# A change to a kernel

A Trainium2 kernel in raw Bass. Each change is traced through the code before it is run; then its result is given, and at the end why.

## The inputs

From the reference program:

~~~python
D_MODEL = 1024
BATCH = 1
SEQ = 128
DEPTH = 2
DEC_BATCH = 1
DEC_SEQ = 256
PAST_LEN = 128
GRID_W = 64
CHUNK = 128
Q_BLOCK = 128
EPS = 1e-6
H_SSD = 8
P_SSD = 64
D_SSD = H_SSD * P_SSD
G_SSD = 2
N_SSD = 64
CONV_W = 5
CONV_DIM = D_SSD + 2 * G_SSD * N_SSD
SSD_PROJ = D_SSD + CONV_DIM + 2 * H_SSD
H_RET = 4
DK_RET = 64
DV_RET = 64
D_RET = H_RET * DV_RET
RET_PROJ = 2 * H_RET * DK_RET + 2 * H_RET * DV_RET
H_MLA = 4
Q_RANK = 256
KV_RANK = 128
NOPE_DIM = 64
ROPE_DIM = 32
V_DIM = 64
D_MLA = H_MLA * V_DIM
MLA_PROJ = Q_RANK + KV_RANK + ROPE_DIM
ROPE_BASE = 10000.0
D_MIX = D_SSD + D_RET + D_MLA
D_IN = SSD_PROJ + RET_PROJ + MLA_PROJ
D_FF = -(-8 * D_MODEL // (3 * 256)) * 256
kernel_name = 'hybrid_ssd_retention_mla_diffusion_step'
~~~

The reference program's inputs, by name, type and shape:

~~~text
x_prompt: float32 [1, 128, 1024]
x_sample: float32 [1, 256, 1024]
c: float32 [1, 1024]
state_ssd: float32 [1, 2, 2, 8, 64, 64]
state_ret: float32 [1, 2, 2, 4, 64, 64]
cache_mla_ckv: float32 [1, 2, 128, 128]
cache_mla_krope: float32 [1, 2, 128, 32]
c_ctx: float32 [1024]
w_ada: float32 [2, 1024, 6144]
b_ada: float32 [2, 6144]
norm1_w: float32 [2, 1024]
w_in: float32 [2, 1024, 2736]
ssd_conv_w: float32 [2, 5, 768]
ssd_conv_b: float32 [2, 768]
ssd_dt_bias: float32 [2, 2, 8]
ssd_A_log: float32 [2, 2, 8]
ssd_D: float32 [2, 8]
ssd_norm_w: float32 [2, 512]
ret_decay_logit: float32 [2, 2, 4]
ret_gn_w: float32 [2, 256]
mla_q_norm_w: float32 [2, 256]
mla_w_uq: float32 [2, 256, 384]
mla_kv_norm_w: float32 [2, 128]
mla_w_ukv: float32 [2, 128, 512]
w_out: float32 [2, 1024, 1024]
norm2_w: float32 [2, 1024]
ffn_w1: float32 [2, 1024, 5632]
ffn_w2: float32 [2, 2816, 1024]
final_norm_w: float32 [1024]
~~~

## The kernel

This version passes the check below. Parts that the changes do not touch are left out, as marked.

~~~python
from contextlib import ExitStack
import numpy as np
import concourse.bass as bass
from concourse import mybir
F32 = mybir.dt.float32
F32R = mybir.dt.float32r
ALU = mybir.AluOpType
ACT = mybir.ActivationFunctionType
AX_X = mybir.AxisListType.X
P = 128
D = 1024
KD = D // P
DEPTH = 2
CTX, LAT = 128, 256
T = CTX + LAT
NCH = T // P
EPS = 1e-6
HS, HSG, NS = 8, 4, 64
HR, HM = 4, 4
RANKQ, RANKKV, ROPE, NOPE = 256, 128, 32, 64
DFF = 2816
KF = DFF // P
KH2 = KF // 2
SCALE = float(NOPE + ROPE) ** -0.5
CONVW = 5
PADT = T + 8
CONVT = T + 4
CS = (0, 132, 260)
LATC = CS[1]
BLK = KD * 2 * P
N_WIN, N_WOUT, N_F1, N_F2 = 12, 4, KF, 2 * KD
KW2 = KD // 2
F2BLK = KH2 * P
NB = N_WIN + N_WOUT + N_F1 + N_F2
PART_TILES = 8
TURNS = 5
CW = 32
ADA_BESIDE = {1: (0, 1), 2: (2, 3), 3: (4, 5), 4: (6, 7)}
def ada_order():
    turns = [(0, 1)]
    for layer in range(DEPTH):
        first = 6 * layer
        turns += [(first + 2,), (first + 3, first + 4)] + [(p,) for p in range(first + 5, min(first + 8, 6 * DEPTH))]
    return [(p, k) for turn in turns for k in range(KD) for p in turn]
assert DEPTH == 2
def columns(*widths):
    return np.concatenate([[0], np.cumsum(widths)]).tolist()
# ... lines 48 to 51 left out
U_RQ, U_RK, U_RV, U_MQ, U_CKV, U_KR, U_Z, U_G = 0, 2, 4, 6, 8, 9, 10, 14
KR0 = NOPE
DVE_STEPS = 68
RSTD = 6
ATT = [(c, h) for c in range(NCH) for h in range(HM)]
NATT = len(ATT)
def program(nc, x_d, const_d, small_d, win_d, wdt_d, wout_d, wf1_d, wf2_d, wada_d, y_d, sssd_d, sret_d, ckv_d, kr_d):
    with ExitStack() as ctx:
        def sb(name, shape, dt=F32, stack=ctx):
            return stack.enter_context(nc.sbuf_tensor(name, shape, dt))
        def sem(name):
            return ctx.enter_context(nc.semaphore(name))
        stage_in0 = sem("stage_in0")
# ... lines 65 to 72 left out
        w_hi = sem("w_hi")
        w_split = sem("w_split")
        w_used = sem("w_used")
        ada_used = sem("ada_used")
# ... lines 77 to 92 left out
        rstd_ready = sem("rstd_ready")
        xn_ready = sem("xn_ready")
        h_whole = sem("h_whole")
        h_hi_ready = sem("h_hi_ready")
        h_ready = sem("h_ready")
        u_ready = sem("u_ready")
        conv_ready = sem("conv_ready")
        v_ready = sem("v_ready")
        dt_taken = sem("dt_taken")
        dt_tr = sem("dt_tr")
        abs_ready = sem("abs_ready")
        exps_ready = sem("exps_ready")
        loga_ready = sem("loga_ready")
        cum_ps = sem("cum_ps")
        cum_ready = sem("cum_ready")
        tedt_ready = sem("tedt_ready")
        tr_ps = sem("tr_ps")
        tr_ready = sem("tr_ready")
        vte_ready = sem("vte_ready")
# ... lines 112 to 142 left out
        krot_ps = sem("krot_ps")
# ... lines 144 to 168 left out
        hid_lo_ready = sem("hid_lo_ready")
        y_ready = sem("y_ready")
        dve_step = sem("dve_step")
        stored = sem("stored")
        stage_in, ada_in = (stage_in0, stage_in1), (ada_in0, ada_in1, ada_in2, ada_in3)
        x = sb("x", [P, KD, T])
        h_hi, h_lo = sb("h_hi", [P, KD, T], F32R), sb("h_lo", [P, KD, T], F32R)
        stage = sb("stage", [P, 2, BLK])
        whi, wlo = sb("whi", [P, 2, BLK], F32R), sb("wlo", [P, 2, BLK], F32R)
        dthi, dtlo = sb("dthi", [P, P], F32R), sb("dtlo", [P, P], F32R)
        adas = sb("adas", [P, 4, BLK // 2])
        small = sb("small", [P, SMALLW])
        const = sb("const", [P, CONSTW])
        cond = sb("cond", [P, KD, CW])
        adac = sb("adac", [P, 512])
        mod = sb("mod", [P, DEPTH * 48, 2])
        modl = sb("modl", [P, 48, 2])
        nv, ny, nt = (sb(n, [P, 2, T]) for n in ("nv", "ny", "nt"))
        upad = sb("upad", [P, 6, PADT])
        ps = ctx.enter_context(nc.psum_tensor("ps", [P, 8, 512], F32))
# ... lines 189 to 192 left out
            adaf = sb("adaf", [P, 3, 4, D], F32, region)
        with ExitStack() as region:
# ... lines 195 to 202 left out
            tedt = sb("tedt", [P, 2, NCH, HS], F32, region)
            cd = sb("cd", [P, 2, HSG], F32, region)
            hs = sb("hs", [P, 2, 256], F32, region)
            hr = sb("hr", [P, 2, 2, 64], F32, region)
            sout = sb("sout", [P, 2, 256], F32, region)
            rout = sb("rout", [P, 2, 2, 64], F32, region)
            att = sb("att", [P, 4, NATT], F32, region)
            ter = sb("ter", [P, 2, HR], F32, region)
            cdr = sb("cdr", [P, 4], F32, region)
            with ExitStack() as part:
                v = sb("v", [P, 6, CONVT], F32, part)
                xt = sb("xt", [P, NCH, 512], F32, part)
                vd = sb("vd", [P, 2, 512], F32, part)
                ew = sb("ew", [P, 2, HSG, P], F32, part)
                stm = sb("stm", [P, 2, 2, P], F32, part)
                with ExitStack() as edge:
                    ec = sb("ec", [P, 2, HSG, P], F32, edge)
                gsq = sb("gsq", [P, 4, T], F32, part)
                vte = [a[:, d].rearrange("p h i -> p (h i)") for a in (ew,) for d in range(2)] + [vd[:, d] for d in range(2)]
# ... lines 222 to 239 left out
        def cc(k, n=P):
            return const[:, k:k + n]
        def sc(k, n=1):
            return small[:, k:k + n]
        def spread(ap, n, shape):
            return ap.unsqueeze(len(shape)).to_broadcast([P, *shape[1:], n])
        def over(ap, n):
            return ap.unsqueeze(1).to_broadcast([ap.shape[0], n, ap.shape[1]])
        ident, ones = cc(K_ID), cc(K_ONE)
        tri = (cc(K_U), cc(K_L))
        after = (cc(K_SL), cc(K_SU))
        eps = cc(K_EPS, 1)
        STATE_JOBS = ((0, 0), (0, 1), (1, 0), (2, 1))
        def beside_ffn(L, j):
            i = nc.s_assert_within(j + L * 2 + (N_F1 // 2 - 4), 1, N_F1 // 2 - 2,
                                   skip_runtime_bounds_check_because="the last layer does one iteration")
            p = nc.s_assert_within(j + L * 6 + 5, 5, 6 * DEPTH - 1,
                                   skip_runtime_bounds_check_because="the last layer does one iteration")
            return i, p, j + L * TURNS + 3
        block = ctx.enter_context(nc.Block())
        @block.sync
        def _(sp):
            def load_ada(p, k, w=1):
                for half in range(w):
                    b = k * w + half
                    sp.wait_ge(ada_used, p * KD + b + 1)
                    sp.dma_start(adas[:, b % 4, :], wada_d[p * KD + b]).then_inc(ada_in[b % 4], 16)
            def load_w(L, n, j, dst, src):
                sp.wait_ge(w_split, L * NB + n + 1)
                sp.dma_start(dst, src).then_inc(stage_in[j], 16)
            sp.dma_start(const[:], const_d).then_inc(const_in, 16)
            sp.dma_start(x[:], x_d).then_inc(x_in, 16)
            with sp.Fori(0, DEPTH) as L:
                load_w(L, 0, 0, stage[:, 0, 0:P], wdt_d[L])
                load_w(L, 1, 1, stage[:, 1, :], win_d[L * (N_WIN - 1)])
                sp.wait_ge(rstd_ready, L * RSTD + 1)
                sp.dma_start(small[:], small_d[L]).then_inc(small_in, 16)
                for n in range(2, N_WIN):
                    load_w(L, n, n % 2, stage[:, n % 2, :], win_d[L * (N_WIN - 1) + (n - 1)])
                    for k in ADA_BESIDE.get(n - 1, ()):
                        load_ada(L * 6 + 2, k)
                    if n == 8:
                        sp.wait_ge(ssd_state, L * 2 + 1)
                        sp.dma_start(sssd_d[L], sout[:].rearrange("p a b -> p (a b)")).then_inc(stored, 16)
                for i in range(2):
                    load_w(L, N_WIN + i, i, stage[:, i, :], wout_d[L * N_WOUT + i])
                for k in range(KD):
                    load_ada(L * 6 + 3, k, 2)
                sp.wait_ge(ret_state, L * 4 + 2)
                sp.dma_start(sret_d[L], rout[:].rearrange("p a b c -> p (a b c)")).then_inc(stored, 16)
                sp.wait_ge(ck_ready, L * 3 + 3)
                sp.dma_start(ckv_d[L], ck[:, 0:CTX]).then_inc(stored, 16)
                sp.dma_start(kr_d[L], u[KR0:KR0 + ROPE, U_KR, 0:CTX]).then_inc(stored, 16)
                for i in range(2, N_WOUT):
                    load_w(L, N_WIN + i, i % 2, stage[:, i % 2, :], wout_d[L * N_WOUT + i])
                for j in range(2):
                    load_w(L, j + N_WIN + N_WOUT, j, stage[:, j, :], wf1_d[L * N_F1 + j])
                def load_up(i):
                    for j in range(2):
                        load_w(L, i * 2 + (j + N_WIN + N_WOUT), j, stage[:, j, :], wf1_d[L * N_F1 + i * 2 + j])
# ... lines 300 to 317 left out
        def _(pe):
            mm, tp = nc.tensor.matmul, nc.tensor.transpose
            def split_mm(out, lhs, rhs, k, n):
                (ah, al), (bh, bl) = lhs, rhs
                mm(out, ah, bh, start=(k == 0), stop=False)
                mm(out, ah, bl, start=False, stop=False)
                return mm(out, al, bh, start=False, stop=(k == n - 1))
            def wtile(j, t):
                return whi[:, j, t * P:(t + 1) * P], wlo[:, j, t * P:(t + 1) * P]
            def hk(k, a=0, b=T):
                return h_hi[:, k, a:b], h_lo[:, k, a:b]
            def w_ready(L, n):
                pe.wait_ge(w_split, L * NB + n + 3)
            def wide_block(L, n, j):
                w_ready(L, n)
                for s in range(2):
                    for k in range(KD):
                        last = split_mm(ps[:, 2 * j + s, 0:T], wtile(j, 2 * k + s), hk(k), k, KD)
                last.then_inc(w_used, 1)
            def ada_block(p, k, w=1, first=False):
                for half in range(w):
                    b = k * w + half
                    src = adaf[:, b // 4, b % 4] if first and b < 12 else adas[:, b % 4]
                    if not first:
                        pe.wait_ge(ada_in[b % 4], p * 32 + 16 * (b // 4) - 32)
                    elif b % 4 == 0:
                        pe.wait_ge(ada_in[b // 4], 16)
                    for j in range(4):
                        last = mm(ps[j * CW:(j + 1) * CW, 4, half * 256:half * 256 + 256], cond[:, k, :],
                                  src[:, j * 256:(j + 1) * 256], start=(b == 0), stop=(b == w * KD - 1))
                    last.then_inc(ada_used, 1)
            def ada_turn(turn, w=1, bank=4):
                pe.wait_ge(ada_out, turn + 1)
                for i in range(2 * w):
                    last = tp(ps[:, bank, i * P:(i + 1) * P], adac[:, i * P:(i + 1) * P], ident)
                last.then_inc(ada_tr, 1)
            def add_square(first, k, src=None):
                pe.wait_ge(sq_ready, first + (k + 1))
                return mm(ps[:, 7, 0:T], ones, sq[:, k, :] if src is None else src, start=(k == 0), stop=(k == KD - 1))
# ... lines 357 to 360 left out
            last.then_inc(ms_ready, 1)
            pe.wait_ge(cond_ready, 1)
            for k in range(KD):
                ada_block(0, k, 2, True)
            ada_turn(0, 2)
            with pe.Fori(0, DEPTH) as L:
                w_ready(L, 1)
                for k in range(KD):
                    pe.wait_ge(h_ready, L * 16 + k + 1)
                    last = split_mm(ps[0:16, 0, 0:T], (dthi[:, k * 16:k * 16 + 16], dtlo[:, k * 16:k * 16 + 16]),
                                    hk(k), k, KD)
                    if k == KD - 1:
                        last.then_inc(w_used, 1)
                    for s in range(2):
                        last = split_mm(ps[:, 2 + s, 0:T], wtile(1, 2 * k + s), hk(k), k, KD)
                last.then_inc(w_used, 1)
                def win_block(n):
                    if n == 2:
                        pe.wait_ge(dt_taken, L + 1)
                    if n >= 3:
                        pe.wait_ge(u_ready, L * (N_WIN - 1) + n - 2)
                    wide_block(L, n, n % 2)
                    for k in ADA_BESIDE.get(n, ()):
                        ada_block(L * 6 + 2, k)
                pe.wait_ge(mod_ready, L * TURNS + 2)
                for k in ADA_BESIDE[1]:
                    ada_block(L * 6 + 2, k)
                win_block(2)
                for c in range(NCH):
                    last = tp(ps[:, 5, c * 16:c * 16 + 16], nt[0:16, 0, c * P:c * P + P], const[0:16, K_ID:K_ID + 16])
                last.then_inc(dt_tr, 1)
# ... lines 392 to 404 left out
                def turn_values(c, bank):
                    for t in range(4):
                        last = tp(ps[:, bank, t * P:t * P + P], v[:, t, CS[c]:CS[c] + P], ident)
                    last.then_inc(tr_ps, 1)
# ... lines 409 to 424 left out
                for c in range(NCH):
                    for g in range(2):
# ... lines 427 to 430 left out
                        mm(ps[:, 7, 0:P], v[rows, 4, CS[c]:CS[c] + P], v[rows, 5, CS[c]:CS[c] + P],
                           start=True, stop=True).then_inc(score_ps, 1)
                        if q:
                            pe.wait_ge(seg_ready, L * 6 + q)
# ... lines 435 to 475 left out
                        last.then_inc(y_ps, 1)
                def mean_square(n, tiles):
                    pe.wait_ge(gsq_ready, L * 4 + n)
                    for m, src in enumerate(tiles):
                        last = mm(ps[:, 7, 0:T], ones, src, start=(m == 0), stop=(m == len(tiles) - 1))
                    last.then_inc(ms_ready, 1)
# ... lines 482 to 518 left out
                            for d in range(2):
                                if (c, d) in ((1, 0), (2, 1)):
                                    st = small[rows, C_H0R + d * 128 + m * 64:C_H0R + d * 128 + m * 64 + 64]
                                else:
                                    st = hr[rows, d, m, :]
                                last = mm(out, st, qr[rows, d, m, :], start=False, stop=(d == 1))
                    last.then_inc(ry_ps, 1)
                hrow = slice(0, NOPE + ROPE)
                perm = const[hrow, K_PERM:K_PERM + NOPE + ROPE]
                mm(ps[hrow, 5, 0:LAT], perm, u[hrow, U_KR, CTX:T], start=True, stop=True).then_inc(krot_ps, 1)
                pe.wait_ge(ry_taken, L + 1)
                for m in range(2):
                    last = mm(ps[:, m, 0:T], cc(K_BD), ry[:, m, :], start=True, stop=True)
                last.then_inc(mu_ps, 1)
                ada_block(L * 6 + 3, 5, 2)
                pe.wait_ge(qn_ready, L * 2 + 2)
                pe.wait_ge(rprob_ready, L * 3 + 3)
                for h in range(HM):
                    if h >= 2:
# ... lines 538 to 578 left out
                def wout_tile(half, m, bank):
                    n = N_WIN + 2 * half + m // 4
                    if m % 4 == 0:
                        w_ready(L, n)
                    for k in range(KW2):
                        last = split_mm(ps[:, bank, 0:T], wtile(n % 2, (m % 4) * KW2 + k), hk(half * KW2 + k), k, KW2)
                    last.then_inc(w_used if m % 4 == 3 else wo_ps, 1)
                def keys(c):
                    return (0, 1) if c == 0 else (CTX, 3)
                for i in range(NATT + 3):
                    if i == 2:
                        ada_turn(L * TURNS + 2, 2)
                    if i < NATT:
# ... lines 592 to 595 left out
                        mm(ps[:, i % 2, 0:nk * P], qh[0:96, h, c * P:c * P + P], kh[0:96, h, k0:k0 + nk * P],
                           start=True, stop=True).then_inc(s_ps, 1)
                    if 0 <= i - 2 < NATT:
                        a = i - 2
# ... lines 600 to 634 left out
                def ffn_up(i, j):
                    pe.wait_ge(hid_ready, L * N_F1 + i * 2 + (j + 1))
                    wide_block(L, i * 2 + (j + N_WIN + N_WOUT), j)
                pe.wait_ge(hid_ready, L * N_F1 + 1)
                w_ready(L, N_WIN + N_WOUT)
                for k in range(KD):
                    pe.wait_ge(h_ready, L * 16 + KD + k + 1)
                    for s in range(2):
                        last = split_mm(ps[:, s, 0:T], wtile(0, 2 * k + s), hk(k), k, KD)
                last.then_inc(w_used, 1)
                ffn_up(0, 1)
                with pe.Fori(1, L * 2 + (N_F1 // 2 - 4)) as i:
# ... lines 647 to 660 left out
                def ffn_down(i, m, first=False):
                    pe.wait_ge(x_ready, L * 24 + i * 2 + (2 * KD + m))
                    for j in range(2):
                        if first and j:
                            pe.wait_ge(hid_lo_ready, L * KF + KF)
                        w_ready(L, i * 4 + (2 * m + j + N_WIN + N_WOUT + N_F1))
                        for t in range(KH2):
                            k = j * KH2 + t
                            last = split_mm(ps[:, m, 0:T], wtile(j, t), (hid_hi[:, k, :], hid_lo[:, k, :]), k, KF)
                        last.then_inc(w_used, 1)
                def next_square(k, slot, start=False, stop=False):
                    pe.wait_ge(sq_ready, L * 16 + k + (2 * KD + 1))
                    mm(ps[:, 7, 0:T], ones, nv[:, slot, :], start=start, stop=stop)\
                        .then_inc(ms_ready if stop else sq_used, 1)
# ... lines 675 to 685 left out
        def _(act):
            f = nc.scalar.activation
            def split_hi(L, n, j, width=BLK):
                act.wait_ge(w_used, L * NB + n + 1)
                act.wait_ge(stage_in[j], in_stage(L, n))
                f(whi[:, j, 0:width], stage[:, j, 0:width], ACT.Copy).then_inc(w_hi, 1)
            def in_stage(L, n):
                if isinstance(n, tuple):
                    i, k = n
                    return L * (16 * NB // 2) + i * 16 + 16 * (k // 2 + 1)
                return L * (16 * NB // 2) + 16 * (n // 2 + 1)
            def split_hi_at(L, i, k, j, width=BLK):
                act.wait_ge(w_used, L * NB + i * 2 + (k + 1))
                act.wait_ge(stage_in[j], in_stage(L, (i, k)))
                f(whi[:, j, 0:width], stage[:, j, 0:width], ACT.Copy).then_inc(w_hi, 1)
            def rstd(val, src, width, inv):
                act.wait_ge(ms_ready, val)
                act.wait_ge(rstd_ready, val)
                y = ny[:, 0:width, :]
                f(y, src, ACT.Ln, bias=eps, scale=inv).then_inc(ln_ready, 1)
                act.wait_ge(ln_ready, val)
                f(y, y, ACT.Exp, scale=-0.5).then_inc(y0_ready, 1)
            def square(k):
                f(sq[:, k, :], x[:, k, :], ACT.Square).then_inc(sq_ready, 1)
            def modulate(L, half):
                a, b = (8, 0) if half == 0 else (32, 24)
                act.wait_ge(fact1 if half == 0 else fact2, L * 2 + 2)
                for k in range(KD):
                    act.wait_ge(xn_ready, L * 16 + (half * KD + k + 1))
                    for st, t0, t1 in ((1, CTX, T), (0, 0, CTX))[:1 + k % 2]:
                        f(sq[:, k, t0:t1], sq[:, k, t0:t1], ACT.Identity, bias=modl[:, b + k, st:st + 1],
                          scale=modl[:, a + k, st:st + 1]).then_inc(h_whole, 1)
                    act.wait_ge(h_whole, L * 32 + half * 16 + 2 * k + 2)
                    f(h_hi[:, k, :], sq[:, k, :], ACT.Copy).then_inc(h_hi_ready, 1)
                    if half == 1 and k == 3:
                        split_hi(L, N_WIN + 5, 1)
                    if half == 0 and k == 3:
                        act.wait_ge(stage_in[0], in_stage(L, 2))
                        f(whi[:, 0, :], stage[:, 0, :], ACT.Copy).then_inc(w_hi, 1)
            def ffn_tile(L, i, j, width):
                act.wait_ge(w_used, L * NB + i * 2 + (j + N_WIN + N_WOUT + 3))
                act.wait_ge(hid_ready, L * N_F1 + i * 2 + (j + 1))
                f(ny[:, j, :], ps[:, 2 * j, 0:T], ACT.Silu).then_inc(silu_ready, 1)
                split_hi_at(L, i, N_WIN + N_WOUT + j + 2, j, width)
                act.wait_ge(hid_ready, L * N_F1 + i * 2 + (j + 3))
                f(hid_hi[:, bass.ds(i * 2 + j, 1), :], nt[:, j:j + 1, :], ACT.Copy).then_inc(hid_hi_ready, 1)
            def mix_high(L, k, src):
                if k < 6:
                    act.wait_ge(mix_src, L * 6 + k + 1)
                f(h_hi[:, k, :], src, ACT.Copy).then_inc(mix_hi, 1)
            def use_exp_and_ln():
                nc.scalar.preload_act_table_set("natural_log_exp_and_others")
            for b in range(4):
                act.dma_start(adaf[:, b] if b < 3 else adas[:],
                              wada_d[4 * b:4 * b + 4].rearrange("b p n -> p b n")).then_inc(ada_in[b], 16)
            act.wait_ge(const_in, 16)
            act.wait_ge(zeroed, 2)
            f(cond[:, :, 0:2], cc(K_COND, 2 * KD).rearrange("p (k s) -> p k s", s=2), ACT.Silu).then_inc(cond_ready, 1)
            act.wait_ge(x_in, 16)
            for k in range(KD):
                square(k)
            use_exp_and_ln()
            with act.Fori(0, DEPTH) as L:
                act.wait_ge(w_used, L * NB + 1)
                act.wait_ge(stage_in[0], in_stage(L, 0))
                f(dthi[:], stage[:, 0, 0:P], ACT.Copy).then_inc(w_hi, 1)
                rstd(L * RSTD + 1, ps[:, 7:8, 0:T], 1, 1.0 / D)
                split_hi(L, 1, 1)
                modulate(L, 0)
                def silu_channels(t):
                    act.wait_ge(conv_ready, L * 6 + t + 1)
                    f(v[:, t, :], v[:, t, :], ACT.Silu, bias=sc(C_CB + t)).then_inc(v_ready, 1)
                def win_out(n):
                    act.wait_ge(w_used, L * NB + n + 3)
                    if n:
                        b = 2 * (n % 2)
                        if n <= 3:
                            f(upad[:, 2 * n - 2:2 * n, 2:2 + CTX], ps[:, b:b + 2, 0:CTX], ACT.Copy)
                            last = f(upad[:, 2 * n - 2:2 * n, LATC + 2:LATC + 2 + LAT], ps[:, b:b + 2, CTX:T], ACT.Copy)
                        elif n == 8:
                            f(u[:, U_CKV, :], ps[:, b, 0:T], ACT.Copy)
                            last = f(u[:, U_KR, :], ps[:, b + 1, 0:T], ACT.Copy)
                        else:
                            last = f(u[:, 2 * n - 8:2 * n - 6, :], ps[:, b:b + 2, 0:T], ACT.Copy)
                        last.then_inc(u_ready, 1)
                    if 0 < n < N_WIN - 1:
                        split_hi(L, n + 2, n % 2)
                win_out(0)
                f(expa[:], sc(C_ALOG, 16), ACT.Exp).then_inc(exps_ready, 1)
                win_out(1)
                win_out(2)
                act.wait_ge(abs_ready, L + 1)
                f(sps[:], spp[:], ACT.Exp, scale=-1.0).then_inc(exps_ready, 1)
                win_out(3)
                act.wait_ge(cum_ps, L + 1)
                f(cum[:].rearrange("p d c h -> p (d c h)"), ps[:, 5, 0:48], ACT.Copy).then_inc(cum_ready, 1)
                f(tedt[:].rearrange("p d c h -> p (d c h)"), ps[:, 5, 48:96], ACT.Exp).then_inc(cum_ready, 1)
                f(cd[:].rearrange("p d h -> p (d h)"), ps[:, 5, 96:104], ACT.Exp).then_inc(cum_ready, 1)
# ... lines 784 to 787 left out
                for c in range(2):
                    act.wait_ge(tr_ps, L * 4 + c + 1)
                    f(xt[:, c, :], ps[:, 6 + c, :], ACT.Copy).then_inc(tr_ready, 1)
                act.wait_ge(tr_ps, L * 4 + 3)
                f(bt[:].rearrange("p c n -> p (c n)"), ps[:, 5, P:P + T], ACT.Copy).then_inc(tr_ready, 1)
                act.wait_ge(tr_ps, L * 4 + 4)
                f(xt[:, 2, :], ps[:, 0, :], ACT.Copy).then_inc(tr_ready, 1)
                win_out(5)
                for c in range(NCH):
                    for g in range(2):
# ... lines 798 to 807 left out
                        if q == 5:
                            for cr in range(NCH):
                                act.wait_ge(kv_ps, L * 3 + cr + 1)
                                f(kvt[:, cr, :], ps[:, 5 + cr, :], ACT.Copy).then_inc(kv_ready, 1)
                        win_out(6 + q)
                        if q == 0:
# ... lines 814 to 827 left out
                rrow = slice(KR0, KR0 + ROPE)
                f(ck[:, P:2 * P], sc(C_CKV, P), ACT.Copy).then_inc(ck_ready, 1)
                f(kr[rrow, 0:CTX], u[rrow, U_KR, 0:CTX], ACT.Copy).then_inc(kr_ready, 1)
                f(kr[rrow, CTX:2 * P], small[rrow, C_KR:C_KR + P], ACT.Copy).then_inc(kr_ready, 1)
                split_hi(L, N_WIN + 1, 1)
                rstd(L * RSTD + 2, ps[:, 7:8, 0:T], 1, 1.0 / (HS * 64))
                f(gsq[:, 0:2, :], u[:, U_MQ:U_MQ + 2, :], ACT.Square).then_inc(gsq_ready, 1)
                f(gsq[:, 2, :], u[:, U_CKV, :], ACT.Square).then_inc(gsq_ready, 1)
                act.wait_ge(w_used, L * NB + N_WIN + 2)
                for k in range(4):
                    mix_high(L, k, u[:, U_Z + k, :])
                rstd(L * RSTD + 3, ps[:, 7:8, 0:T], 1, 1.0 / RANKQ)
                rstd(L * RSTD + 4, ps[:, 7:8, 0:T], 1, 1.0 / RANKKV)
                for h in range(HM):
                    act.wait_ge(q_ps, L * HM + h + 1)
                    f(qh[0:96, h, :], ps[0:96, 2 + h % 2, 0:T], ACT.Copy).then_inc(q_taken, 1)
                    if h == 1:
                        act.wait_ge(centred, L + 1)
                        f(ry2[:], ry[:], ACT.Square).then_inc(gsq_ready, 1)
                rstd(L * RSTD + 5, ps[:, 0:2, 0:T], 2, 1.0)
                for h in range(HM):
                    act.wait_ge(k_ps, L * HM + h + 1)
                    f(kh[0:64, h, :], ps[0:64, 2 + h % 2, 0:512], ACT.Copy).then_inc(k_ready, 1)
                for kt in range(4):
                    act.wait_ge(vm_ps, L * 4 + kt + 1)
                    f(vm[:, kt, :], ps[:, 2 if kt % 2 else 7, 0:256], ACT.Copy).then_inc(vm_ready, 1)
                for i in range(NATT + 2):
                    if i < NATT:
# ... lines 856 to 861 left out
                    if i >= 2:
# ... lines 863 to 865 left out
                        if a >= 2:
                            act.wait_ge(my_ps, L * NATT + a - 1)
                        f(pt[:, a % 2, 0:nk * P], ps[:, 2 + a % 2, 0:nk * P], ACT.Copy).then_inc(pt_ready, 1)
                    if i == 4:
                        for k in range(2):
# ... lines 871 to 892 left out
                def down_split(i, m):
                    for j in range(2):
                        k = 2 * m + j + N_WIN + N_WOUT + N_F1
                        act.wait_ge(w_used, L * NB + i * 4 + (k + 3))
                        act.wait_ge(stage_in[j], L * (16 * NB // 2) + i * 32 + 16 * (k // 2 + 2))
                        f(whi[:, j, 0:F2BLK], stage[:, j, 0:F2BLK], ACT.Copy).then_inc(w_hi, 1)
                def down_square(i, m, first=False):
                    act.wait_ge(x_ready, L * 24 + i * 2 + (m + 2 + 2 * KD))
                    if not first:
                        act.wait_ge(sq_used, L * (KD - 1) + i * 2 + (m - 1))
                    f(nv[:, m, :], x[:, bass.ds(i * 2 + m, 1), :].rearrange("p o t -> p (o t)"), ACT.Square)\
                        .then_inc(sq_ready, 1)
# ... lines 905 to 917 left out
        def _(dve):
            steps = [0]
            tt, ts, stt = nc.vector.tensor_tensor, nc.vector.tensor_scalar, nc.vector.scalar_tensor_tensor
            def step(L, ins):
                steps[0] += 1
                ins.then_inc(dve_step, 1)
                dve.wait_ge(dve_step, (0 if L is None else L * DVE_STEPS) + steps[0])
            def split_lo(L, n, j, width=BLK):
                if isinstance(n, tuple):
                    dve.wait_ge(w_hi, L * NB + n[0] * 2 + (n[1] + 1))
                else:
                    dve.wait_ge(w_hi, L * NB + (n + 1))
                tt(wlo[:, j, 0:width], stage[:, j, 0:width], whi[:, j, 0:width].bitcast(F32), ALU.subtract)\
                    .then_inc(w_split, 1)
            def ada_rows(p, w=1):
                dve.wait_ge(ada_used, p * KD + w * KD + 4)
                nc.vector.tensor_copy(adac[:, 0:w * 256], ps[:, 4, 0:w * 256]).then_inc(ada_out, 1)
            def ada_mod(turn, p, w=1, bank=4):
                dve.wait_ge(ada_tr, turn + 1)
                for half in range(w):
                    for st in range(2):
                        t0 = (p + half) * PART_TILES
                        last = nc.vector.tensor_tensor(
                            mod[:, bass.ds(t0, PART_TILES), st].rearrange("p (j i) -> p j i", j=4),
                            ps[:, bank, half * 256:half * 256 + 256].rearrange("p (i j w) -> p j i w", i=2, j=4)[:, :, :, st],
                            const[:, bass.ds(t0 + K_BADA, PART_TILES)].rearrange("p (j i) -> p j i", j=4), ALU.add)
                last.then_inc(mod_ready, 1)
            def rstd(L, val, src, width, inv):
                n, y, t = nv[:, 0:width, :], ny[:, 0:width, :], nt[:, 0:width, :]
                dve.wait_ge(ln_ready, val)
                ts(n, src, -0.5 * inv, -0.5 * EPS, ALU.mult, ALU.add)
                dve.wait_ge(y0_ready, val)
                step(L, tt(t, y, y, ALU.mult))
                step(L, tt(t, t, n, ALU.mult))
                stt(n, t, 1.5, y, ALU.add, ALU.mult).then_inc(rstd_ready, 1)
                dve.wait_ge(rstd_ready, val + 1)
            def normed(L, half):
                def scaled(k):
                    tt(sq[:, k, :], x[:, k, :], nv[:, 0, :], ALU.mult).then_inc(xn_ready, 1)
# ... lines 957 to 959 left out
                for k in range(KD):
# ... lines 961 to 966 left out
                    if k == KD - 1:
                        dve.wait_ge(w_split, L * NB + (2 if half == 0 else N_WIN + 5) + 3)
                    dve.wait_ge(h_hi_ready, L * 16 + (half * KD + k + 1))
                    tt(h_lo[:, k, :], sq[:, k, :], h_hi[:, k, :].bitcast(F32), ALU.subtract).then_inc(h_ready, 1)
            def mix_low(L, k, src):
                dve.wait_ge(mix_hi, L * KD + k + 1)
                tt(h_lo[:, k, :], src, h_hi[:, k, :].bitcast(F32), ALU.subtract).then_inc(mix_ready, 1)
            def residual(L, bank, m, gate):
                for s, (t0, t1) in enumerate(((0, CTX), (CTX, T))):
                    xm = x[:, m:m + 1, t0:t1] if isinstance(m, int) else x[:, bass.ds(m, 1), t0:t1]
                    gm = modl[:, gate + m, s:s + 1] if isinstance(m, int) else modl[:, bass.ds(m + gate, 1), s]
                    last = stt(xm, ps[:, bank:bank + 1, t0:t1], gm, xm, ALU.mult, ALU.add)
                last.then_inc(x_ready, 1)
            def wout_residual(L, half, m, bank):
                if m % 4 == 3:
                    dve.wait_ge(w_used, L * NB + N_WIN + 2 * half + m // 4 + 3)
                else:
                    dve.wait_ge(wo_ps, L * 12 + half * 6 + m // 4 * 3 + m % 4 + 1)
                residual(L, bank, m, 16)
            def mixer_gates(L):
                dve.wait_ge(mod_ready, L * TURNS + 3)
                nc.vector.tensor_copy(modl[:, 16:24, :], mod[:, base(L, 16), :]).then_inc(gate1_ready, 1)
                dve.wait_ge(gate1_ready, L + 1)
            def base(L, k):
                return bass.ds(L * 48 + k, 8)
# ... lines 992 to 995 left out
            dve.sem_inc(x_ready, 1)
            dve.sem_inc(mod_ready, 1)
            dve.sem_inc(rstd_ready, 1)
            dve.sem_inc(w_split, 2)
            dve.sem_inc(hid_ready, 2)
            ada_rows(0, 2)
            ada_mod(0, 0, 2)
            with dve.Fori(0, DEPTH) as L:
                dve.wait_ge(w_hi, L * NB + 1)
                tt(dtlo[:], stage[:, 0, 0:P], dthi[:].bitcast(F32), ALU.subtract).then_inc(w_split, 1)
                rstd(L, L * RSTD + 1, ps[:, 7:8, 0:T], 1, 1.0 / D)
                dve.wait_ge(small_in, L * 16 + 16)
                dve.wait_ge(mod_ready, L * TURNS + 2)
                nc.vector.tensor_copy(modl[:, 0:8, :], mod[:, base(L, 0), :]).then_inc(fact1, 1)
                stt(modl[:, 8:16, :], mod[:, base(L, 8), :], 1.0, spread(sc(C_N1, KD), 2, [P, KD]), ALU.add, ALU.mult)\
                    .then_inc(fact1, 1)
                dve.wait_ge(fact1, L * 2 + 2)
                normed(L, 0)
                ts(spx[:, 48:60], sc(C_LGB, 12), -1.0, None, ALU.mult)
                def conv_pair(t):
                    dve.wait_ge(u_ready, L * (N_WIN - 1) + t // 2 + 1)
                    for w in range(CONVW):
                        for a in (t, t + 1):
# ... lines 1019 to 1025 left out
                            elif a == t + 1:
                                step(L, ins)
                dve.wait_ge(w_used, L * NB + 3)
                nc.vector.tensor_copy(nt[0:16, 0, :], ps[0:16, 0, 0:T]).then_inc(dt_taken, 1)
                split_lo(L, 3, 1)
# ... lines 1031 to 1046 left out
                stt(loga[:].rearrange("p c d h -> p c (d h)"), dts[:, 0:48].rearrange("p (c n) -> p c n", c=NCH), -1.0,
                    over(expa[:], NCH), ALU.mult, ALU.mult).then_inc(loga_ready, 1)
                ts(lg[:], dts[:, 48:60], -1.0, None, ALU.mult).then_inc(loga_ready, 1)
                conv_pair(2)
                conv_pair(4)
                dve.wait_ge(cum_ready, L * 3 + 3)
                for d in range(2):
                    tt(tedt[:, d], tedt[:, d], dts[:, 0:48].rearrange("p (c d h) -> p d c h", c=NCH, d=2)[:, d],
                       ALU.mult).then_inc(tedt_ready, 1)
                dve.wait_ge(w_split, L * NB + 5 + 3)
                split_lo(L, 6, 0)
                h4 = "p (d h n) -> p (d h) n"
# ... lines 1059 to 1068 left out
                def skip(c):
                    dve.wait_ge(y_ps, L * 6 + 2 * c + 2)
                    for m in range(4):
                        vin = v[:, m, CS[c]:CS[c] + P]
                        last = stt(vin, vin, sc(C_DSK + m), ps[:, 4, m * P:m * P + P], ALU.mult, ALU.add)
                    last.then_inc(ssd_y, 1)
                for c in range(NCH):
                    for g in range(2):
# ... lines 1077 to 1095 left out
                        if c:
                            rows = slice(g * 64, g * 64 + 64)
                            w = ec[rows].rearrange("p d h i -> p (d h) i")
                            tt(w, w, over(v[rows, 5, CS[c]:CS[c] + P], 2 * HSG), ALU.mult).then_inc(qsc_ready, 1)
                        dve.wait_ge(e_ready, L * 6 + q + 1)
                        dve.wait_ge(stm_ready, L * 12 + 2 * q + 2)
                        for d in range(2):
                            tt(ew[:, d], ew[:, d], over(stm[:, d, g, :], HSG), ALU.mult).then_inc(prob_ready, 1)
                        if q < 5:
                            split_lo(L, 8 + q, q % 2)
                        if q == 4:
                            dve.wait_ge(rexp_ready, L + 1)
                            for d in range(2):
                                for o in range(2):
                                    last = stt(rmt[d][:, o], rmt[d][:, o], 0.125, over(tri[d], 2), ALU.mult, ALU.mult)
                            step(L, last)
                            tt(rm, rmt[0], rmt[1], ALU.add).then_inc(rmat_ready, 1)
                            ts(ter[:], ter[:], 0.125, None, ALU.mult).then_inc(rmat_ready, 1)
                skip(NCH - 1)
                def ret_end(s):
                    c, d = STATE_JOBS[s]
                    dve.wait_ge(rst_ps, L * 4 + s + 1)
                    bank = ps[:, 5 + s % 2, 0:128].rearrange("p (m n) -> p m n", m=2)
                    if s < 2:
                        last = nc.vector.tensor_copy(rout[:, d], bank)
                    else:
                        for m in range(2):
                            last = stt(hr[:, d, m, :], sc(C_H0R + d * 128 + m * 64, 64), cdr[:, 2 * m + d:2 * m + d + 1],
                                       bank[:, m, :], ALU.mult, ALU.add)
                    last.then_inc(ret_state, 1)
                def ret_probs(c):
                    dve.wait_ge(rscore_ps, L * 3 + c + 1)
                    if c:
                        dve.wait_ge(ry_ps, L * 3 + c)
                    tt(rp[:], ps[:, 2:4, 0:256].rearrange("p o (m i) -> p o m i", m=2), rm, ALU.mult)\
                        .then_inc(rprob_ready, 1)
# ... lines 1132 to 1163 left out
                dve.wait_ge(mu_ps, L + 1)
                tt(ry[:], ry[:], ps[:, 0:2, 0:T], ALU.subtract).then_inc(centred, 1)
                rrow = slice(KR0, KR0 + ROPE)
                cos, sin = const[rrow, K_COS:K_COS + LAT], const[rrow, K_SIN:K_SIN + LAT]
                dve.wait_ge(krot_ps, L + 1)
                tt(rt[rrow, 0, :], ps[rrow, 5, 0:LAT], sin, ALU.mult)
                step(L, tt(kr[rrow, 256:512], u[rrow, U_KR, CTX:T], cos, ALU.mult))
# ... lines 1171 to 1223 left out
                def ffn_tile(i, j, width):
                    dve.wait_ge(silu_ready, L * N_F1 + i * 2 + (j + 1))
                    tt(nt[:, j, :], ny[:, j, :], ps[:, 2 * j + 1, 0:T], ALU.mult).then_inc(hid_ready, 1)
                    split_lo(L, (i, N_WIN + N_WOUT + j + 2), j, width)
                    dve.wait_ge(hid_hi_ready, L * N_F1 + i * 2 + (j + 1))
                    hk = bass.ds(i * 2 + j, 1)
                    tt(hid_lo[:, hk, :], nt[:, j:j + 1, :], hid_hi[:, hk, :].bitcast(F32), ALU.subtract)\
                        .then_inc(hid_lo_ready, 1)
# ... lines 1232 to 1245 left out
                def ffn_out(i, m, more):
                    for j in range(2):
                        k = 2 * m + j + N_WIN + N_WOUT + N_F1
                        if m == 0 or more:
                            dve.wait_ge(w_hi, L * NB + i * 4 + (k + 3))
                            tt(wlo[:, j, 0:F2BLK], stage[:, j, 0:F2BLK], whi[:, j, 0:F2BLK].bitcast(F32),
                               ALU.subtract).then_inc(w_split, 1)
                    dve.wait_ge(w_used, L * NB + i * 4 + (2 * m + 1 + N_WIN + N_WOUT + N_F1 + 3))
                    residual(L, m, i * 2 + m, 40)
                with dve.Fori(0, KD // 2 - 1) as i:
# ... lines 1256 to 1265 left out
        def _(pool):
            g = nc.gpsimd
            dtv = dts[:, 0:48].rearrange("p (c d h) -> p c d h", c=NCH, d=2)
            def split_lo(L, n, j):
                pool.wait_ge(w_split, L * NB + n + 2)
                pool.wait_ge(w_hi, L * NB + n + 1)
                g.tensor_tensor(wlo[:, j, :], stage[:, j, :], whi[:, j, :].bitcast(F32), ALU.subtract)\
                    .then_inc(w_split, 1)
            with pool.Fori(0, DEPTH) as L:
                for n in (1, 2, 4, 5):
# ... lines 1276 to 1339 left out
OUTS = [(P, KD, T), (DEPTH, P, 512), (DEPTH, P, 256), (DEPTH, P, CTX), (DEPTH, ROPE, CTX)]
def kernel(x_prompt, x_sample, c, state_ssd, state_ret, cache_mla_ckv, cache_mla_krope, c_ctx, w_ada, b_ada, norm1_w,
# ... lines 1342 to 1346 left out
    cat = np.concatenate
    arr = np.asarray
    def tiles(a):
        a = arr(a)
        return np.moveaxis(a.reshape(*a.shape[:-1], -1, P), -1, -2)
    def blocks(a, width):
        a = arr(a)
        k, m = a.shape[1] // P, a.shape[2] // width
        return a.reshape(n, k, P, m, width).transpose(0, 3, 2, 1, 4).reshape(n, m, P, k * width)
    def everywhere(a):
        a = arr(a).reshape(n, 1, -1)
        return np.broadcast_to(a, (n, P, a.shape[2]))
    def by_rows(a):
        a = np.moveaxis(arr(a).reshape(n, -1, arr(a).shape[-1] // 2, 2), 1, 2)
        a = np.moveaxis(a, 3, 1).reshape(n, 2, -1)
        return np.repeat(a, 64, axis=1)
    xt = cat([arr(x_prompt)[0], arr(x_sample)[0]]).T.reshape(KD, P, T).transpose(1, 0, 2)
    w_in = arr(w_in)
    starts = (512, 768, 1024, 1296, 1552, 1808, 2320, None, 0, 256, 2064)
    cols = [w_in[:, :, s:s + 256] if s is not None else
            cat([w_in[:, :, 2576:2704], w_in[:, :, 2640:2736], np.zeros((n, D, 32), np.float32)], axis=2)
            for s in starts]
    win = blocks(cat(cols, axis=2), 256).reshape(n * (N_WIN - 1), P, BLK)
    wdt = blocks(w_in[:, :, 1280:1296], 16).reshape(n, P, P)
    wout = arr(w_out).reshape(n, 2, KW2, P, 2, 4, P).transpose(0, 1, 4, 3, 5, 2, 6).reshape(n * N_WOUT, P, BLK)
    f1 = arr(ffn_w1).reshape(n, D, 2, KF, P).transpose(0, 1, 3, 2, 4).reshape(n, D, 2 * DFF)
    wf1 = blocks(f1, 256).reshape(n * N_F1, P, BLK)
    wf2 = arr(ffn_w2).reshape(n, 2, KH2, P, KD, P).transpose(0, 4, 1, 3, 2, 5).reshape(n * N_F2, P, F2BLK)
    wada = arr(w_ada).reshape(n, KD, P, 6, D).transpose(0, 3, 1, 2, 4).reshape(n * 6 * KD, P, D)
    wada = wada[[p * KD + k for p, k in ada_order()]]
    kr = np.zeros((n, P, P), np.float32)
    kr[:, KR0:KR0 + ROPE] = arr(cache_mla_krope)[0].transpose(0, 2, 1)
    h0s = arr(state_ssd)[0].reshape(n, 2, 2, HSG, 64, 64).transpose(0, 2, 4, 1, 3, 5).reshape(n, P, 512)
# ... lines 1380 to 1386 left out
        arr(mla_w_uq).reshape(n, 2, P, 384).transpose(0, 2, 1, 3).reshape(n, P, 768), arr(mla_w_ukv)], axis=2)
    assert small.shape[2] == SMALLW
    conds = np.stack([tiles(arr(c_ctx)), tiles(arr(c)[0])], axis=-1).reshape(P, 2 * KD)
    const = constants(tiles(b_ada).transpose(1, 0, 2).reshape(P, n * 48), tiles(final_norm_w), conds)
    nc = _bacc.Bacc("TRN2", target_bir_lowering=False, num_devices=1)
    arrays, args = {}, []
    for name, a in dict(x=xt, const=const, small=small, win=win, wdt=wdt, wout=wout, wf1=wf1, wf2=wf2,
# ... lines 1394 to 1396 left out
        args.append(nc.dram_tensor(f"{name}_dram", a.shape, mybir.dt.from_np(a.dtype), kind="ExternalInput").ap())
    for i, shape in enumerate(OUTS):
        args.append(nc.dram_tensor(f"out_{i}_dram", shape, F32, kind="ExternalOutput").ap())
# ... lines 1400 to 1409 left out
~~~

## The check

Each version is built for the chip and then run in the instruction-level simulator with its race detector on. The run must end, and the outputs must be finite and agree with the reference within bounds. A version can fail by a data race, a semaphore race, a deadlock, NaN or inf, wrong values, a read of memory that it has not written, or a refusal by the build. The simulator fills memory that was never written with NaN and refuses most reads of bytes that still belong to an earlier tile.

## Change 1, to the kernel above

~~~diff
--- before.py
+++ after.py
@@ -28,10 +28,12 @@
 CS = (0, 132, 260)
 LATC = CS[1]
 BLK = KD * 2 * P
+ONE = KD * P
 N_WIN, N_WOUT, N_F1, N_F2 = 12, 4, KF, 2 * KD
 KW2 = KD // 2
 F2BLK = KH2 * P
 NB = N_WIN + N_WOUT + N_F1 + N_F2
+N_CKV = 8
 PART_TILES = 8
 TURNS = 5
 CW = 32
@@ -99,6 +101,7 @@
         conv_ready = sem("conv_ready")
         v_ready = sem("v_ready")
         dt_taken = sem("dt_taken")
+        krope_taken = sem("krope_taken")
         dt_tr = sem("dt_tr")
         abs_ready = sem("abs_ready")
         exps_ready = sem("exps_ready")
@@ -175,7 +178,6 @@
         h_hi, h_lo = sb("h_hi", [P, KD, T], F32R), sb("h_lo", [P, KD, T], F32R)
         stage = sb("stage", [P, 2, BLK])
         whi, wlo = sb("whi", [P, 2, BLK], F32R), sb("wlo", [P, 2, BLK], F32R)
-        dthi, dtlo = sb("dthi", [P, P], F32R), sb("dtlo", [P, P], F32R)
         adas = sb("adas", [P, 4, BLK // 2])
         small = sb("small", [P, SMALLW])
         const = sb("const", [P, CONSTW])
@@ -209,6 +211,9 @@
             att = sb("att", [P, 4, NATT], F32, region)
             ter = sb("ter", [P, 2, HR], F32, region)
             cdr = sb("cdr", [P, 4], F32, region)
+            with ExitStack() as part:
+                sb("first_gap", [P, 6 * CONVT + NCH * 512], F32, part)
+                first_hi, first_lo = (sb(n, [P, ONE], F32R, part) for n in ("first_hi", "first_lo"))
             with ExitStack() as part:
                 v = sb("v", [P, 6, CONVT], F32, part)
                 xt = sb("xt", [P, NCH, 512], F32, part)
@@ -250,6 +255,8 @@
         after = (cc(K_SL), cc(K_SU))
         eps = cc(K_EPS, 1)
         STATE_JOBS = ((0, 0), (0, 1), (1, 0), (2, 1))
+        def win_width(n):
+            return ONE if n == N_CKV else BLK
         def beside_ffn(L, j):
             i = nc.s_assert_within(j + L * 2 + (N_F1 // 2 - 4), 1, N_F1 // 2 - 2,
                                    skip_runtime_bounds_check_because="the last layer does one iteration")
@@ -270,12 +277,13 @@
             sp.dma_start(const[:], const_d).then_inc(const_in, 16)
             sp.dma_start(x[:], x_d).then_inc(x_in, 16)
             with sp.Fori(0, DEPTH) as L:
-                load_w(L, 0, 0, stage[:, 0, 0:P], wdt_d[L])
+                load_w(L, 0, 0, stage[:, 0, 0:ONE], wdt_d[L])
                 load_w(L, 1, 1, stage[:, 1, :], win_d[L * (N_WIN - 1)])
                 sp.wait_ge(rstd_ready, L * RSTD + 1)
                 sp.dma_start(small[:], small_d[L]).then_inc(small_in, 16)
                 for n in range(2, N_WIN):
-                    load_w(L, n, n % 2, stage[:, n % 2, :], win_d[L * (N_WIN - 1) + (n - 1)])
+                    w = win_width(n)
+                    load_w(L, n, n % 2, stage[:, n % 2, 0:w], win_d[L * (N_WIN - 1) + (n - 1), :, 0:w])
                     for k in ADA_BESIDE.get(n - 1, ()):
                         load_ada(L * 6 + 2, k)
                     if n == 8:
@@ -328,11 +336,11 @@
                 return h_hi[:, k, a:b], h_lo[:, k, a:b]
             def w_ready(L, n):
                 pe.wait_ge(w_split, L * NB + n + 3)
-            def wide_block(L, n, j):
+            def wide_block(L, n, j, tiles=2):
                 w_ready(L, n)
-                for s in range(2):
+                for s in range(tiles):
                     for k in range(KD):
-                        last = split_mm(ps[:, 2 * j + s, 0:T], wtile(j, 2 * k + s), hk(k), k, KD)
+                        last = split_mm(ps[:, 2 * j + s, 0:T], wtile(j, tiles * k + s), hk(k), k, KD)
                 last.then_inc(w_used, 1)
             def ada_block(p, k, w=1, first=False):
                 for half in range(w):
@@ -367,7 +375,7 @@
                 w_ready(L, 1)
                 for k in range(KD):
                     pe.wait_ge(h_ready, L * 16 + k + 1)
-                    last = split_mm(ps[0:16, 0, 0:T], (dthi[:, k * 16:k * 16 + 16], dtlo[:, k * 16:k * 16 + 16]),
+                    last = split_mm(ps[:, 0, 0:T], (first_hi[:, k * P:k * P + P], first_lo[:, k * P:k * P + P]),
                                     hk(k), k, KD)
                     if k == KD - 1:
                         last.then_inc(w_used, 1)
@@ -377,9 +385,10 @@
                 def win_block(n):
                     if n == 2:
                         pe.wait_ge(dt_taken, L + 1)
+                        pe.wait_ge(krope_taken, L + 1)
                     if n >= 3:
                         pe.wait_ge(u_ready, L * (N_WIN - 1) + n - 2)
-                    wide_block(L, n, n % 2)
+                    wide_block(L, n, n % 2, win_width(n) // ONE)
                     for k in ADA_BESIDE.get(n, ()):
                         ada_block(L * 6 + 2, k)
                 pe.wait_ge(mod_ready, L * TURNS + 2)
@@ -525,7 +534,9 @@
                     last.then_inc(ry_ps, 1)
                 hrow = slice(0, NOPE + ROPE)
                 perm = const[hrow, K_PERM:K_PERM + NOPE + ROPE]
-                mm(ps[hrow, 5, 0:LAT], perm, u[hrow, U_KR, CTX:T], start=True, stop=True).then_inc(krot_ps, 1)
+                krow = slice(KR0, KR0 + ROPE)
+                mm(ps[hrow, 5, 0:LAT], const[krow, K_PERM:K_PERM + NOPE + ROPE], u[krow, U_KR, CTX:T],
+                   start=True, stop=True).then_inc(krot_ps, 1)
                 pe.wait_ge(ry_taken, L + 1)
                 for m in range(2):
                     last = mm(ps[:, m, 0:T], cc(K_BD), ry[:, m, :], start=True, stop=True)
@@ -746,9 +757,10 @@
                 square(k)
             use_exp_and_ln()
             with act.Fori(0, DEPTH) as L:
-                act.wait_ge(w_used, L * NB + 1)
+                act.wait_ge(w_used, L * NB + 2)
                 act.wait_ge(stage_in[0], in_stage(L, 0))
-                f(dthi[:], stage[:, 0, 0:P], ACT.Copy).then_inc(w_hi, 1)
+                act.wait_ge(ada_used, 4 + 12)
+                f(first_hi[:], stage[:, 0, 0:ONE], ACT.Copy).then_inc(w_hi, 1)
                 rstd(L * RSTD + 1, ps[:, 7:8, 0:T], 1, 1.0 / D)
                 split_hi(L, 1, 1)
                 modulate(L, 0)
@@ -757,19 +769,20 @@
                     f(v[:, t, :], v[:, t, :], ACT.Silu, bias=sc(C_CB + t)).then_inc(v_ready, 1)
                 def win_out(n):
                     act.wait_ge(w_used, L * NB + n + 3)
-                    if n:
+                    if n == 0:
+                        f(u[KR0:KR0 + ROPE, U_KR, :], ps[KR0:KR0 + ROPE, 0, 0:T], ACT.Copy).then_inc(krope_taken, 1)
+                    else:
                         b = 2 * (n % 2)
                         if n <= 3:
                             f(upad[:, 2 * n - 2:2 * n, 2:2 + CTX], ps[:, b:b + 2, 0:CTX], ACT.Copy)
                             last = f(upad[:, 2 * n - 2:2 * n, LATC + 2:LATC + 2 + LAT], ps[:, b:b + 2, CTX:T], ACT.Copy)
-                        elif n == 8:
-                            f(u[:, U_CKV, :], ps[:, b, 0:T], ACT.Copy)
-                            last = f(u[:, U_KR, :], ps[:, b + 1, 0:T], ACT.Copy)
+                        elif n == N_CKV:
+                            last = f(u[:, U_CKV, :], ps[:, b, 0:T], ACT.Copy)
                         else:
                             last = f(u[:, 2 * n - 8:2 * n - 6, :], ps[:, b:b + 2, 0:T], ACT.Copy)
                         last.then_inc(u_ready, 1)
                     if 0 < n < N_WIN - 1:
-                        split_hi(L, n + 2, n % 2)
+                        split_hi(L, n + 2, n % 2, win_width(n + 2) if n + 2 < N_WIN else BLK)
                 win_out(0)
                 f(expa[:], sc(C_ALOG, 16), ACT.Exp).then_inc(exps_ready, 1)
                 win_out(1)
@@ -1002,7 +1015,7 @@
             ada_mod(0, 0, 2)
             with dve.Fori(0, DEPTH) as L:
                 dve.wait_ge(w_hi, L * NB + 1)
-                tt(dtlo[:], stage[:, 0, 0:P], dthi[:].bitcast(F32), ALU.subtract).then_inc(w_split, 1)
+                tt(first_lo[:], stage[:, 0, 0:ONE], first_hi[:].bitcast(F32), ALU.subtract).then_inc(w_split, 1)
                 rstd(L, L * RSTD + 1, ps[:, 7:8, 0:T], 1, 1.0 / D)
                 dve.wait_ge(small_in, L * 16 + 16)
                 dve.wait_ge(mod_ready, L * TURNS + 2)
@@ -1102,7 +1115,7 @@
                         for d in range(2):
                             tt(ew[:, d], ew[:, d], over(stm[:, d, g, :], HSG), ALU.mult).then_inc(prob_ready, 1)
                         if q < 5:
-                            split_lo(L, 8 + q, q % 2)
+                            split_lo(L, 8 + q, q % 2, win_width(8 + q) if 8 + q < N_WIN else BLK)
                         if q == 4:
                             dve.wait_ge(rexp_ready, L + 1)
                             for d in range(2):
@@ -1364,10 +1377,12 @@
     w_in = arr(w_in)
     starts = (512, 768, 1024, 1296, 1552, 1808, 2320, None, 0, 256, 2064)
     cols = [w_in[:, :, s:s + 256] if s is not None else
-            cat([w_in[:, :, 2576:2704], w_in[:, :, 2640:2736], np.zeros((n, D, 32), np.float32)], axis=2)
-            for s in starts]
-    win = blocks(cat(cols, axis=2), 256).reshape(n * (N_WIN - 1), P, BLK)
-    wdt = blocks(w_in[:, :, 1280:1296], 16).reshape(n, P, P)
+            np.zeros((n, D, 256), np.float32) for s in starts]
+    win = blocks(cat(cols, axis=2), 256)
+    win[:, N_CKV - 1, :, :ONE] = blocks(w_in[:, :, 2576:2704], P)[:, 0]
+    win = win.reshape(n * (N_WIN - 1), P, BLK)
+    wdt = blocks(cat([w_in[:, :, 1280:1296], np.zeros((n, D, KR0 - 16), np.float32), w_in[:, :, 2704:2736],
+                      np.zeros((n, D, P - KR0 - ROPE), np.float32)], axis=2), P).reshape(n, P, ONE)
     wout = arr(w_out).reshape(n, 2, KW2, P, 2, 4, P).transpose(0, 1, 4, 3, 5, 2, 6).reshape(n * N_WOUT, P, BLK)
     f1 = arr(ffn_w1).reshape(n, D, 2, KF, P).transpose(0, 1, 3, 2, 4).reshape(n, D, 2 * DFF)
     wf1 = blocks(f1, 256).reshape(n * N_F1, P, BLK)
~~~

### Trace

1. The hunks, in order:
- Constants ONE = 1024 and N_CKV = 8.
- New semaphore krope_taken.
- dthi and dtlo removed. first_hi and first_lo are added, each [P,1024] F32R, after a gap in a part of the region.
- win_width.
- SP: block 0 loads 1024 columns and block 8 loads 1024.
- PE: wide_block gets tiles; block 0 writes all 128 rows of bank 0; win_block(2) waits krope_taken; the krot matmul contracts rows 64..95 only.
- ACT: block 0 waits w_used +2 and ada_used 16, then writes first_hi. win_out(0) copies rows 64..95 of bank 0 to u slot U_KR. win_out(8) writes U_CKV only. Split widths change.
- DVE: first_lo, and the split_lo width.
- Host: packing of win and wdt.

2. Addresses. The gap is 6*388 + 3*512 = 3864 floats, exactly v plus xt in the next part. So first_hi (1024 floats) lies on vd (2*512), and first_lo on ew (2*4*128 = 1024). The part ends where ew ends, below the stm, ec and gsq of its sibling, so the peak does not grow. Removing dthi and dtlo frees 1 KiB.

3. Does first_hi overwrite adaf while PE reads it? Adaf is 12 blocks. `ada_rows(0, 2)` waits for 0 + 16 + 4 = 20 after 16 blocks, so the counter starts at 4. The new `ada_used >= 4 + 12` means that blocks 0..11 are used. The increments sit on the matmuls, which the Trainium skill says complete in program order. Each adaf DMA was awaited by PE before its reads. Could this wait hang? Those blocks need cond_ready, the squares and the DMAs, all issued earlier on ACT. It closes at L=0, and at L=1 the count is already larger.

4. What does `w_used >= L*NB + 2` mean? `split_hi` waits n+1 and needs blocks up to n-2, which is n-1 increments, so the start value is 2. At L=0 the wait is met at once. At L=1 it is 56 = 2 + 54: every block of layer 0, the last down projection included. The old +1 left one block open, harmless for a private dthi. Now hid_lo, vd and ew of layer 0 can share these bytes, and their PE reads are over. A cycle? The last down block needs w_hi and w_split, issued by ACT and DVE before their next trip, so none.

5. Are vd and ew rewritten while block 0 is still being read? DVE reads first_hi after w_hi 1. PE reads both under w_ready(L,1), w_split >= 4, which covers blocks 0 and 1. The printed later work on ew goes through e_ready and stm_ready, and vd is used with the transposed xt. These follow conv, dt_tr or tr_ps, all downstream of PE finishing block 0. The exact vd writers are left out. Sq is live at the same time as first_hi; its declaration is left out, but ACT writes it in the prologue beside live adaf.

6. Stage slot 0: the load waits w_split L*NB+1, ACT copies 1024 columns after stage_in[0], and DVE subtracts the same 1024. Block 2 is loaded only at w_split >= 3, after DVE's subtraction. Modulate's split of block 2 into whi[:,0] remains free of block 0, which still has its own buffer.

7. Bank 0. Block 0 now writes 128 rows. The prior reader is the DVE residual of layer 0, before h_ready. Afterwards DVE reads rows 0..15 and ACT rows 64..95, both after w_used L*NB+3, possibly together. Is that a bank collision? These are quadrants 0 and 2. The Trainium skill's PSUM page says that different quadrants of one bank ran clean, and collisions are per bank and quadrant. The next PE write is block 2 in bank 0, behind dt_taken and krope_taken, both L+1. ACT reaches win_out(0) without needing block 2, so there is no deadlock. Start partition 64 with 32 rows suits ACT.

8. U_KR. The old packing put 2640:2736 in rows 0..95, so rows 64..95 held 2704:2736, and rows 0..63 were filler. The new wdt is 16 + 48 zeros + 32 (2704:2736) + 32 zeros = 128 columns, landing on rows 0..15 and 64..95. Does anyone still read rows 0..63 of that slot? The krot matmul did; it now takes `u[krow, ...]` with const rows 64..95. Its operands share partitions 64..95, K=32, M=96, and the output starts at 0. If perm is zero in rows 0..63 for columns 64..95, as a rope permutation needs, the result is unchanged; constants are partly left out. The sp DMA, the kr copy and the DVE multiply use rows 64..95.

9. Order of the earlier U_KR write. PE waits krope_taken before block 2, so krot and everything released by later PE increments sees it. ACT's own kr copy comes after many such PE waits; DVE reads after krot_ps; SP reads after ck_ready 3, produced from later blocks. Does the write collide with sq, should that be near u? PE's last block 0 matmul waited h_ready 8, so sq is already consumed. For L=1, the old DMA from u is counted in stored; the wait on stored is left out. The hidden buffers share the region, and the DMA precedes the whole FFN, but the printed lines do not show the edge.

10. Block 8. SP loads 1024 columns. ACT splits it in win_out(6) with win_width(8) = 1024, DVE at q=0 with 1024. PE runs tiles = 1: wtile(0, k), k = 0..7, covering 0..1023, into bank 0 only, and ACT reads bank 0 only. Other n keep 2048: n=12 from `n + 2 < N_WIN else BLK`. Counts of w_hi, w_split, w_used, u_ready and stage_in stay one per block. Block 10 reloads slot 0 whole.

11. Host. `blocks(..., P)` gives (n,1,P,1024), and `[:, 0]` fits `win[:, 7, :, :1024]`. In it, k*128 + column matches wtile(0,k). Block n=8 is index 7, the None entry. Win is a fresh copy because of the transpose, hence writable. Wdt reshapes to (n,P,1024), and PE slices k*128.

12. No certain fault appears. The riskiest access is first_hi/first_lo on shared region bytes, closed by `ada_used >= 16` in the first trip and `w_used >= L*NB + 2` in the second. The early U_KR write is closed by krope_taken. Residual doubt lies in the left-out stored wait and in the simultaneous reads of bank 0 by two engines. The forecast is a pass.

Verdict before the run: it passes the check (chance of passing: 79 in 100).

### Result

The version passed the check. It also gave the right result on a Trainium2 chip.

## Why change 1 passed

A near version failed with a data race:

~~~text
RaceCondition: Single-core race (core 0)
WRITE(first_hi) without proper synchronization with prior op READ(adaf) which is PE instruction #45, but this WRITE is only synchronized with PE instructions through #0.
Prior Instruction I-767 :  PE Matmult out=[dt.float32@ps_set+2304:[[4096, 32], [1, 256]]] in=[dt.float32@adaf_set+9216:[[12288, 128], [1, 256]], dt.float32@cond_set+128:[[256, 128], [1, 32]]] start_tensor_calc=False stop_tensor_calc=False tile_size=(128, 32) tile_position=(0, 0) 
[cut]
~~~

From that version to this one:

~~~diff
--- before.py
+++ after.py
@@ -535,5 +535,7 @@
                 hrow = slice(0, NOPE + ROPE)
                 perm = const[hrow, K_PERM:K_PERM + NOPE + ROPE]
-                mm(ps[hrow, 5, 0:LAT], perm, u[hrow, U_KR, CTX:T], start=True, stop=True).then_inc(krot_ps, 1)
+                krow = slice(KR0, KR0 + ROPE)
+                mm(ps[hrow, 5, 0:LAT], const[krow, K_PERM:K_PERM + NOPE + ROPE], u[krow, U_KR, CTX:T],
+                   start=True, stop=True).then_inc(krot_ps, 1)
                 pe.wait_ge(ry_taken, L + 1)
                 for m in range(2):
@@ -758,4 +760,5 @@
                 act.wait_ge(w_used, L * NB + 2)
                 act.wait_ge(stage_in[0], in_stage(L, 0))
+                act.wait_ge(ada_used, 4 + 12)
                 f(first_hi[:], stage[:, 0, 0:ONE], ACT.Copy).then_inc(w_hi, 1)
                 rstd(L * RSTD + 1, ps[:, 7:8, 0:T], 1, 1.0 / D)
@@ -768,5 +771,5 @@
                     act.wait_ge(w_used, L * NB + n + 3)
                     if n == 0:
-                        f(u[:, U_KR, :], ps[:, 0, 0:T], ACT.Copy).then_inc(krope_taken, 1)
+                        f(u[KR0:KR0 + ROPE, U_KR, :], ps[KR0:KR0 + ROPE, 0, 0:T], ACT.Copy).then_inc(krope_taken, 1)
                     else:
                         b = 2 * (n % 2)
~~~

The weakest place is ACT's write of `first_hi` in the first trip. `first_hi` reuses bytes of `adaf`, which PE still reads for the first ada blocks. `act.wait_ge(w_used, L * NB + 2)` cannot help at L=0, since the counter starts at 2, which agrees with the message's "only synchronized with PE instructions through #0". The added `act.wait_ge(ada_used, 4 + 12)` does: `ada_rows(0, 2)` waits for 20 after 16 blocks, so the count starts at 4, and 16 means that blocks 0..11, all that `adaf` holds, are consumed.

The near version lacked that line. Its message names the pair: WRITE(first_hi) against READ(adaf) by Matmult I-767, at adaf element 9216 = 9 * 1024, block 9, and ps element 2304 = 4 * 512 + 256, bank 4, second half. Block 9 is among the twelve.

`first_lo` follows through `w_hi`, and DVE had already waited for 20 in `ada_rows`. At L=1, `w_used` must reach 56, so all 54 blocks of layer 0 are done. The deciding rule, that shared bytes need a semaphore between the last reader on one engine and the new writer on another, comes from the code's allocation and the message. The skill's TensorE page supports counting on the last matmul: they complete in program order.

The trace in hindsight. The forecast was right. Step 3 decided it, with the start value 4 and blocks 0..11; step 4 covers the second trip with 56 = 2 + 54. Step 7 is right that the two readers of bank 0 use quadrants 0 and 2, which the PSUM page reports clean. Steps 5, 8 and 9 rested on left-out lines: the `vd` writers, the contents of `perm`, and the wait on `stored`. The pass, with the correct result on the chip, settles the doubt about `perm` for the values. The simulator's pass reports no race over the `stored` edge or the `vd` writers. That edge itself remains unprinted, and one correct chip run does not prove an order.

To carry over. When a buffer moves onto bytes shared with a start-up buffer, check that its first write waits on the counter of that buffer's last reader, and recount the start values: a loop wait such as `L * NB + 2` may be met at once in trip 0.
